# Building the query-side gate-bias rows for the packed forgetting-attention scores on the Pool engine, and their ordering with the DMA that packs the query halves

A Trainium2 kernel in raw Bass, reviewed for correctness before it was run.

## The reference

~~~python
import jax, jax.numpy as jnp
from jax import lax
import numpy as np
import math
D_MODEL = 1024
BATCH = 1
SEQ = 512
DEPTH = 1
D_MIX = D_MODEL
C_CONV = D_MIX // 2
C_POOL = D_MIX - C_CONV
CONV_HEADS = 8
CONV_WIDTH = 31
POOL_WINDOWS = (2, 4, 8, 16)
N_POOL_GROUPS = len(POOL_WINDOWS)
POOL_GROUP = C_POOL // N_POOL_GROUPS
D_IN = 2 * C_CONV + C_POOL
D_FF = ((8 * D_MODEL // 3 + 255) // 256) * 256
RMS_EPS = 1e-6
LN_EPS = 1e-5
def rmsnorm(x, g):
    xf = x.astype(jnp.float32)
    y = xf * lax.rsqrt(jnp.mean(xf * xf, axis=-1, keepdims=True) + RMS_EPS)
    return (y * g.astype(jnp.float32)).astype(x.dtype)
def layernorm(x, g, b):
    xf = x.astype(jnp.float32)
    mu = jnp.mean(xf, axis=-1, keepdims=True)
    var = jnp.mean(jnp.square(xf - mu), axis=-1, keepdims=True)
    y = (xf - mu) * lax.rsqrt(var + LN_EPS)
    return (y * g.astype(jnp.float32) + b.astype(jnp.float32)).astype(x.dtype)
def conformer_conv_group(a, gate, w_dw, b_dw, ln_g, ln_b):
    u = a * jax.nn.sigmoid(gate)
    k = w_dw.astype(u.dtype)[:, None, :]
    v = lax.conv_general_dilated(
        u, k, window_strides=(1,), padding=[(CONV_WIDTH - 1, 0)],
        dimension_numbers=("NWC", "WIO", "NWC"),
        feature_group_count=C_CONV) + b_dw.astype(u.dtype)
    v = layernorm(v, ln_g, ln_b)
    return jax.nn.silu(v)
def multiscale_pool_group(p, w_pool, s_pool):
    seq = p.shape[1]
    pos = jnp.arange(seq)
    outs = []
    for i, w in enumerate(POOL_WINDOWS):
        seg = p[..., i * POOL_GROUP:(i + 1) * POOL_GROUP].astype(jnp.float32)
        cs = jnp.cumsum(seg, axis=1)
        lag = jnp.pad(cs, ((0, 0), (w, 0), (0, 0)))[:, :seq]
        cnt = jnp.minimum(pos + 1, w).astype(jnp.float32)[None, :, None]
        y = ((cs - lag) / cnt - seg).astype(p.dtype)
        outs.append(jnp.einsum("bsg,gh->bsh", y, w_pool[i]))
    return jnp.concatenate(outs, axis=-1) * s_pool
def swiglu(x, w_gate, w_up, w_down):
    return (jax.nn.silu(x @ w_gate) * (x @ w_up)) @ w_down
def first_inputs(seed: int = 0) -> dict:
    key = jax.random.key(seed)
    ks = jax.random.split(key, 20)
    f = jnp.float32
    n = lambda k, s, sc: jax.random.normal(k, s, f) * sc
    return {
        "x": jax.random.normal(ks[0], (BATCH, SEQ, D_MODEL), f),
        "g_mix": 1.0 + n(ks[1], (DEPTH, D_MODEL), 0.05),
        "w_in": n(ks[2], (DEPTH, D_MODEL, D_IN), D_MODEL ** -0.5),
        "b_in": n(ks[3], (DEPTH, D_IN), 0.02),
        "w_dw": n(ks[4], (DEPTH, CONV_WIDTH, C_CONV), CONV_WIDTH ** -0.5),
        "b_dw": n(ks[5], (DEPTH, C_CONV), 0.02),
        "ln_g": 1.0 + n(ks[6], (DEPTH, C_CONV), 0.05),
        "ln_b": n(ks[7], (DEPTH, C_CONV), 0.02),
        "w_pool": n(ks[8], (DEPTH, N_POOL_GROUPS, POOL_GROUP, POOL_GROUP), POOL_GROUP ** -0.5),
        "s_pool": 1.0 + n(ks[9], (DEPTH, C_POOL), 0.1),
        "w_out": n(ks[10], (DEPTH, D_MIX, D_MODEL), D_MIX ** -0.5),
        "g_ffn": 1.0 + n(ks[11], (DEPTH, D_MODEL), 0.05),
        "w_gate": n(ks[12], (DEPTH, D_MODEL, D_FF), D_MODEL ** -0.5),
        "w_up": n(ks[13], (DEPTH, D_MODEL, D_FF), D_MODEL ** -0.5),
        "w_down": n(ks[14], (DEPTH, D_FF, D_MODEL), D_FF ** -0.5),
        "g_final": 1.0 + n(ks[15], (D_MODEL,), 0.05),
    }
def first_block(x, g_mix, w_in, b_in, w_dw, b_dw, ln_g, ln_b, w_pool, s_pool,
              w_out, g_ffn, w_gate, w_up, w_down, g_final):
    h = x
    for l in range(DEPTH):
        xn = rmsnorm(h, g_mix[l])
        z = xn @ w_in[l] + b_in[l]
        a = z[..., :C_CONV]
        gate = z[..., C_CONV:2 * C_CONV]
        p = z[..., 2 * C_CONV:]
        y_conv = conformer_conv_group(a, gate, w_dw[l], b_dw[l], ln_g[l], ln_b[l])
        y_pool = multiscale_pool_group(p, w_pool[l], s_pool[l])
        y = jnp.concatenate([y_conv, y_pool], axis=-1)
        h = h + y @ w_out[l]
        h = h + swiglu(rmsnorm(h, g_ffn[l]), w_gate[l], w_up[l], w_down[l])
    return rmsnorm(h, g_final)
DEPTH_2 = 2
CHUNK = 64
Q_BLOCK = 128
N_A_LAYERS = DEPTH_2 // 2
N_B_LAYERS = DEPTH_2 - N_A_LAYERS
HEAD_DIM = 64
FOX_HEADS = D_MODEL // HEAD_DIM
DIFF_HEADS = D_MODEL // (2 * HEAD_DIM)
DIFF_V_DIM = 2 * HEAD_DIM
D_FF_2 = 2816
CONV_WIDTH_2 = 3
ROPE_THETA = 10000.0
RMS_EPS_2 = 1e-5
DN_ALPHA = (2 * DEPTH_2) ** 0.25
DN_BETA = (8 * DEPTH_2) ** -0.25
def _layer_norm(x, g, b):
    xf = x.astype(jnp.float32)
    mu = jnp.mean(xf, axis=-1, keepdims=True)
    var = jnp.mean(jnp.square(xf - mu), axis=-1, keepdims=True)
    y = (xf - mu) * lax.rsqrt(var + LN_EPS)
    return (y * g.astype(jnp.float32) + b.astype(jnp.float32)).astype(x.dtype)
def _rope_tables(seq_len):
    inv_freq = 1.0 / (ROPE_THETA ** (jnp.arange(0, HEAD_DIM, 2, dtype=jnp.float32) / HEAD_DIM))
    ang = jnp.arange(seq_len, dtype=jnp.float32)[:, None] * inv_freq[None, :]
    return jnp.cos(ang), jnp.sin(ang)
def _apply_rope(t, cos, sin):
    half = t.shape[-1] // 2
    t1, t2 = t[..., :half], t[..., half:]
    c = cos.astype(t.dtype)
    s = sin.astype(t.dtype)
    return jnp.concatenate([t1 * c - t2 * s, t2 * c + t1 * s], axis=-1)
def _heads(t, n_heads, d):
    b, s, _ = t.shape
    return t.reshape(b, s, n_heads, d).transpose(0, 2, 1, 3)
def _merge_blocks(o):
    nb, b, h, qb, dv = o.shape
    return o.transpose(1, 0, 3, 2, 4).reshape(b, nb * qb, h * dv)
def _fox_attention(x, w_in, b_f, w_out):
    b, s, d = x.shape
    proj = x @ w_in
    q = _heads(proj[..., :d], FOX_HEADS, HEAD_DIM)
    k = _heads(proj[..., d:2 * d], FOX_HEADS, HEAD_DIM)
    v = _heads(proj[..., 2 * d:3 * d], FOX_HEADS, HEAD_DIM)
    f_logit = proj[..., 3 * d:].astype(jnp.float32) + b_f.astype(jnp.float32)
    c = jnp.cumsum(jax.nn.log_sigmoid(f_logit), axis=1).transpose(0, 2, 1)
    scale = HEAD_DIM ** -0.5
    kpos = jnp.arange(s)
    def block(i):
        start = i * Q_BLOCK
        qb = lax.dynamic_slice_in_dim(q, start, Q_BLOCK, axis=2)
        cb = lax.dynamic_slice_in_dim(c, start, Q_BLOCK, axis=2)
        logits = jnp.einsum('bhqd,bhkd->bhqk', qb, k).astype(jnp.float32) * scale
        logits = logits + cb[..., :, None] - c[..., None, :]
        qpos = start + jnp.arange(Q_BLOCK)
        mask = kpos[None, :] <= qpos[:, None]
        p = jax.nn.softmax(jnp.where(mask, logits, -jnp.inf), axis=-1).astype(v.dtype)
        return jnp.einsum('bhqk,bhkd->bhqd', p, v)
    o = lax.map(block, jnp.arange(s // Q_BLOCK))
    return _merge_blocks(o) @ w_out
def _shared_kv(x, w_kv, cos, sin):
    b, s, _ = x.shape
    kw = 2 * DIFF_HEADS * HEAD_DIM
    proj = x @ w_kv
    k = proj[..., :kw].reshape(b, s, 2, DIFF_HEADS, HEAD_DIM).transpose(2, 0, 3, 1, 4)
    k1 = _apply_rope(k[0], cos, sin)
    k2 = _apply_rope(k[1], cos, sin)
    v = _heads(proj[..., kw:], DIFF_HEADS, DIFF_V_DIM)
    return k1, k2, v
def _diff_attention(x, k1, k2, v, w_q, lam_p, subln_g, w_out, lambda_init, cos, sin):
    b, s, _ = x.shape
    qp = (x @ w_q).reshape(b, s, 2, DIFF_HEADS, HEAD_DIM).transpose(2, 0, 3, 1, 4)
    q1 = _apply_rope(qp[0], cos, sin)
    q2 = _apply_rope(qp[1], cos, sin)
    lp = lam_p.astype(jnp.float32)
    lam = jnp.exp(jnp.sum(lp[0] * lp[1])) - jnp.exp(jnp.sum(lp[2] * lp[3])) + lambda_init
    scale = HEAD_DIM ** -0.5
    kpos = jnp.arange(s)
    def block(i):
        start = i * Q_BLOCK
        qb1 = lax.dynamic_slice_in_dim(q1, start, Q_BLOCK, axis=2)
        qb2 = lax.dynamic_slice_in_dim(q2, start, Q_BLOCK, axis=2)
        qpos = start + jnp.arange(Q_BLOCK)
        mask = kpos[None, :] < ((qpos // CHUNK) + 1)[:, None] * CHUNK
        s1 = jnp.einsum('bhqd,bhkd->bhqk', qb1, k1).astype(jnp.float32) * scale
        s2 = jnp.einsum('bhqd,bhkd->bhqk', qb2, k2).astype(jnp.float32) * scale
        p1 = jax.nn.softmax(jnp.where(mask, s1, -jnp.inf), axis=-1)
        p2 = jax.nn.softmax(jnp.where(mask, s2, -jnp.inf), axis=-1)
        a = (p1 - lam * p2).astype(v.dtype)
        return jnp.einsum('bhqk,bhkd->bhqd', a, v)
    o = lax.map(block, jnp.arange(s // Q_BLOCK)).astype(jnp.float32)
    o = o * lax.rsqrt(jnp.mean(jnp.square(o), axis=-1, keepdims=True) + RMS_EPS_2)
    o = (o * subln_g.astype(jnp.float32) * (1.0 - lambda_init)).astype(x.dtype)
    return _merge_blocks(o) @ w_out
def _conv_ffn(x, w_in, conv_w, conv_b, w_out):
    s = x.shape[1]
    u = x @ w_in
    up = jnp.pad(u, ((0, 0), (CONV_WIDTH_2 - 1, 0), (0, 0)))
    u = sum(conv_w[j] * up[:, j:j + s] for j in range(CONV_WIDTH_2)) + conv_b
    g, val = u[..., :D_FF_2], u[..., D_FF_2:]
    return (jax.nn.silu(g) * val) @ w_out
def second_inputs(seed: int = 0) -> dict:
    key = jax.random.key(seed)
    ks = jax.random.split(key, 20)
    d = D_MODEL
    f32 = jnp.float32
    nrm = lambda k, shape, sc: jax.random.normal(k, shape, f32) * sc
    return {
        'x': jax.random.normal(ks[0], (BATCH, SEQ, d), f32),
        'a_w_in': nrm(ks[1], (N_A_LAYERS, d, 3 * d + FOX_HEADS), d ** -0.5),
        'a_b_f': jax.random.uniform(ks[2], (N_A_LAYERS, FOX_HEADS), f32, 1.0, 6.0),
        'a_w_out': nrm(ks[3], (N_A_LAYERS, d, d), DN_BETA * d ** -0.5),
        'kv_w': nrm(ks[4], (d, 2 * DIFF_HEADS * HEAD_DIM + DIFF_HEADS * DIFF_V_DIM), d ** -0.5),
        'b_w_q': nrm(ks[5], (N_B_LAYERS, d, 2 * DIFF_HEADS * HEAD_DIM), d ** -0.5),
        'b_lambda': nrm(ks[6], (N_B_LAYERS, 4, HEAD_DIM), 0.1),
        'b_subln_g': 1.0 + nrm(ks[7], (N_B_LAYERS, DIFF_V_DIM), 0.02),
        'b_w_out': nrm(ks[8], (N_B_LAYERS, DIFF_HEADS * DIFF_V_DIM, d), DN_BETA * d ** -0.5),
        'ffn_w_in': nrm(ks[9], (DEPTH_2, d, 2 * D_FF_2), d ** -0.5),
        'ffn_conv_w': nrm(ks[10], (DEPTH_2, CONV_WIDTH_2, 2 * D_FF_2), CONV_WIDTH_2 ** -0.5),
        'ffn_conv_b': nrm(ks[11], (DEPTH_2, 2 * D_FF_2), 0.02),
        'ffn_w_out': nrm(ks[12], (DEPTH_2, D_FF_2, d), DN_BETA * D_FF_2 ** -0.5),
        'ln_attn_g': 1.0 + nrm(ks[13], (DEPTH_2, d), 0.02),
        'ln_attn_b': nrm(ks[14], (DEPTH_2, d), 0.02),
        'ln_ffn_g': 1.0 + nrm(ks[15], (DEPTH_2, d), 0.02),
        'ln_ffn_b': nrm(ks[16], (DEPTH_2, d), 0.02),
    }
def second_block(x, a_w_in, a_b_f, a_w_out, kv_w, b_w_q, b_lambda, b_subln_g, b_w_out,
              ffn_w_in, ffn_conv_w, ffn_conv_b, ffn_w_out,
              ln_attn_g, ln_attn_b, ln_ffn_g, ln_ffn_b):
    cos, sin = _rope_tables(x.shape[1])
    k1 = k2 = v = None
    for layer in range(DEPTH_2):
        if layer < N_A_LAYERS:
            h = _fox_attention(x, a_w_in[layer], a_b_f[layer], a_w_out[layer])
        else:
            j = layer - N_A_LAYERS
            lambda_init = 0.8 - 0.6 * math.exp(-0.3 * layer)
            h = _diff_attention(x, k1, k2, v, b_w_q[j], b_lambda[j], b_subln_g[j], b_w_out[j],
                                lambda_init, cos, sin)
        x = _layer_norm(DN_ALPHA * x + h, ln_attn_g[layer], ln_attn_b[layer])
        f = _conv_ffn(x, ffn_w_in[layer], ffn_conv_w[layer], ffn_conv_b[layer], ffn_w_out[layer])
        x = _layer_norm(DN_ALPHA * x + f, ln_ffn_g[layer], ln_ffn_b[layer])
        if layer == N_A_LAYERS - 1:
            k1, k2, v = _shared_kv(x, kv_w, cos, sin)
    return x
def setup_inputs(seed=0):
    out = dict(first_inputs(seed))
    for name, value in second_inputs(seed + 1).items():
        if name != "x":
            out[name + "_2"] = value
    return out
def reference(
    x, g_mix, w_in, b_in, w_dw, b_dw, ln_g, ln_b, w_pool, s_pool, w_out, g_ffn, w_gate, w_up,
    w_down, g_final, a_w_in_2, a_b_f_2, a_w_out_2, kv_w_2, b_w_q_2, b_lambda_2, b_subln_g_2,
    b_w_out_2, ffn_w_in_2, ffn_conv_w_2, ffn_conv_b_2, ffn_w_out_2, ln_attn_g_2, ln_attn_b_2,
    ln_ffn_g_2, ln_ffn_b_2,
):
    x = first_block(
        x, g_mix, w_in, b_in, w_dw, b_dw, ln_g, ln_b, w_pool, s_pool, w_out, g_ffn, w_gate,
        w_up, w_down, g_final,
    )
    return second_block(
        x, a_w_in_2, a_b_f_2, a_w_out_2, kv_w_2, b_w_q_2, b_lambda_2, b_subln_g_2, b_w_out_2,
        ffn_w_in_2, ffn_conv_w_2, ffn_conv_b_2, ffn_w_out_2, ln_attn_g_2, ln_attn_b_2,
        ln_ffn_g_2, ln_ffn_b_2,
    )
_drawn_inputs = setup_inputs
def setup_inputs(seed=0):
    import zlib
    import numpy as np
    out = dict(_drawn_inputs(seed))
    spreads = {}
    factors = {'b_in': 5.846, 'ln_b': 5.491, 'b_subln_g_2': 8.0, 'ffn_conv_b_2': 6.331}
    for name, (base, spread) in spreads.items():
        noise = np.random.default_rng([zlib.crc32(name.encode()), seed]).standard_normal(out[name].shape)
        drawn = base * np.exp(spread * noise) if base else spread * noise
        out[name] = __import__('jax').numpy.asarray(drawn.astype(out[name].dtype))
    for name, factor in factors.items():
        out[name] = (out[name] * factor).astype(out[name].dtype)
    return out
~~~

## The kernel before

This version failed with a data race:

~~~text
RaceCondition: Serialization hazard (Pool instruction with Q7 core 4 reading SBUF partitions 64-79 then Pool instruction with Q7 core 0 reading SBUF partitions 64-79): the earlier instruction is Pool instruction #329 and engine Pool is only synchronized with Pool instructions through #327 when the current instruction issues; two Q7 cores both reading, or both writing, the same 16 SBUF partitions at the same time can corrupt data and hang the Pool engine (seen on trn2 hardware). Make the Pool engine wait for the earlier instruction's completion before it issues the current one.
Earlier instruction:
I-1134 :  PL TensorTensor wait:S[w_hi]>=R[Pool_tmp_1131] out=[dt.float32r@WL_set+256:[[2048, 128], [1, 256]]] in=[dt.float32@raw_set+2304:[[4096, 128], [1, 256]], dt.float32@WH_set+256:[[2048, 128], [1, 256]]] op=AluOpType.subtract  update:S[w_lo]++1
Current instruction:
I-1135 :  PL TensorCopy out=[dt.float32r@QB_set+131072:[[2048, 64], [1, 1024]]] in=[dt.float32@hot_set:R[Pool_tmp_1142][[16, 64], [1, 2], [0, 512]]]  update:S[bias_in]++1
~~~

Parts that the change does not touch are left out, as marked.

~~~python
from contextlib import ExitStack, contextmanager
import numpy as np
import concourse.bass as bass
from concourse import mybir
P = 128
S = 512
D = 1024
DT = D // P
QT = S // P
C_CONV = 512
CT = C_CONV // P
TAPS = 31
WINDOWS = (2, 4, 8, 16)
PAD = 16
D_FF = 2816
FT = D_FF // P
HEAD = 64
FOX_HEADS = D // HEAD
CHUNK = 64
RMS_EPS, LN_EPS, SUB_EPS = 1e-6, 1e-5, 1e-5
ALPHA = 4.0 ** 0.25
LAMBDA_INIT = 0.8 - 0.6 * float(np.exp(-0.3))
MASKED = -1.0e30
UNITS = DT
UNIT = (8, 8, 4, 4)
LN_EXP_SET = 6
DOWN = (6, 6, 5, 5)
# ... lines 28 to 31 left out
ALU = mybir.AluOpType
ACT = mybir.ActivationFunctionType
AX_X = mybir.AxisListType.X
OPEN = 1
RAW = 4
SPLIT = 2
STAGES = {}
# ... lines 39 to 45 left out
IN_ORDER = [("gate", 0), ("value", 0), ("pool", 0), ("pool", 1), ("gate", 1), ("value", 1),
            ("gate", 3), ("value", 3), ("gate", 2), ("value", 2), ("pool", 2), ("pool", 3)]
PE_TILE = 3
X_LOADS = 4
FOX_STEPS = (2,) * 12
DIFF_STEPS = (2, 2, 2, 2, 2, 2, 2, 2, 1, 3, 3, 1)
DIAG_CHUNK = 8
NORMS = ["x", "conv", "out", "down0", "out1", "down1", "out2", "down2"]
NORM = [0, 2, 3, 4, 5, 6, 7]
CENTRED = [NORMS.index(x) for x in ("conv", "out1", "down1", "out2", "down2")]
LAST_TURN = [STAGES[x][1] + DT if x in STAGES else None for x in NORMS]
SIZES = {"down0": 2 * DOWN, "down1": 2 * DOWN, "down2": 2 * DOWN}
# ... lines 58 to 64 left out
ROWS_OF = [_row, TAPS * CT, 2 * 44, 2 * 44, 2 * 44, 2 * 44]
# ... lines 66 to 106 left out
def two_blocks(nc, A, out):
    ctx = ExitStack()
    with ctx:
        def sb(name, shape, dt=F32, stack=None):
            return (stack or ctx).enter_context(nc.sbuf_tensor(name, shape, dt))
        def pb(name, dt=F32):
            return ctx.enter_context(nc.psum_tensor(name, [P, 512], dt))
        def sem(name):
            return ctx.enter_context(nc.semaphore(name))
# ... lines 116 to 118 left out
        XH = sb("XH", [P, DT, S], F32R)
        XL = sb("XL", [P, DT, S], F32R)
        raw = sb("raw", [P, RAW, DT, P])
        WH = sb("WH", [P, SPLIT, DT, P], F32R)
        WL = sb("WL", [P, SPLIT, DT, P], F32R)
        par = sb("par", [P, 6 * P])
        ident = sb("ident", [P, P])
        ones = sb("ones", [P, P])
        identr = sb("identr", [P, P], F32R)
# ... lines 128 to 136 left out
        xin = sb("xin", [P, QT, D], stack=first)
        prow = sb("prow", [P, 6, P], stack=first)
        upad = sb("upad", [P, CT, TAPS - 1 + S], stack=first)
        sig = sb("sig", [P, 2, S], stack=first)
        vconv = sb("vconv", [P, CT, S], stack=first)
        ppad = sb("ppad", [P, CT, PAD + S], stack=first)
        psums = sb("psums", [P, 2, PAD + S], stack=first)
        ypool = sb("ypool", [P, CT, S], stack=first)
        wpool = sb("wpool", [P, CT, P], stack=first)
        mixp = sb("mixp", [P, 2, S], stack=first)
        tap_h = sb("tap_h", [P, TAPS], F32R, stack=first)
        tap_l = sb("tap_l", [P, TAPS], stack=first)
        dg_h = sb("dg_h", [P, TAPS, P], F32R, stack=first)
        dg_l = sb("dg_l", [P, TAPS, P], F32R, stack=first)
        u_h = sb("u_h", [P, TAPS - 1 + S], F32R, stack=first)
        u_l = sb("u_l", [P, TAPS - 1 + S], F32R, stack=first)
        cnts = sb("cnts", [P, PAD], stack=first)
        icnt = sb("icnt", [P, PAD], stack=first)
        first.close()
        ffn = ExitStack()
        HH = sb("HH", [P, FT, S], F32R, stack=ffn)
        HL = sb("HL", [P, FT, S], F32R, stack=ffn)
        act_g = sb("act_g", [P, 2, S], stack=ffn)
        hid = sb("hid", [P, 2, S], stack=ffn)
        ffn.close()
        att = ExitStack()
        VH = sb("VH", [P, 2, S], F32R, stack=att)
        VL = sb("VL", [P, 2, S], F32R, stack=att)
        PTH = sb("PTH", [P, 2, QT, S], F32R, stack=att)
        PTL = sb("PTL", [P, 2, QT, S], F32R, stack=att)
        OH = sb("OH", [P, DT, S], F32R, stack=att)
        OL = sb("OL", [P, DT, S], F32R, stack=att)
        pmap = sb("pmap", [P, 4, S], stack=att)
        fox = ExitStack()
        wf = sb("wf", [P, DT, FOX_HEADS], stack=fox)
        hot = sb("hot", [P, FOX_HEADS], stack=fox)
        QX = sb("QX", [P, 2, 2, S], F32R, stack=fox)
        QB = sb("QB", [P, 2, 2, S], F32R, stack=fox)
        KX = sb("KX", [P, 2, S], F32R, stack=fox)
        KB = sb("KB", [P, 2, S], F32R, stack=fox)
        fox.close()
        dif = ExitStack()
        QKH = sb("QKH", [P, 2, 2, S], F32R, stack=dif)
        QKL = sb("QKL", [P, 2, 2, S], F32R, stack=dif)
        rope = sb("rope", [P, 2, S], stack=dif)
        lamr = sb("lamr", [1, 4 * HEAD], stack=dif)
        dif.close()
        att.close()
        vt = work[:, 0, :]
        rot = work[:, 1, :]
        qk = work[:, 2, :]
        osb = work[:, 3, :]
        osq = work[:, 4, :]
        CC = work[:, 5, :].bitcast(F32R)
        back = ExitStack()
        yout = sb("yout", [P, 2 * QT, S], stack=back)
        back.close()
        lam_row = [small[0:1, 40:42], small[0:1, 42:44], small[0:1, 44:45]]
        bank = [pb("bank0"), pb("bank1")]
        sc = [pb("score0"), pb("score1")]
        tb = [pb("turned0"), pb("turned1")]
        ob = [pb("attended0"), pb("attended1")]
        y_bank = tb + ob + bank + sc
        x_in = sems("x_in", X_LOADS)
        rows0_in = sem("rows0_in")
        par_in = sem("par_in")
        small_in = sem("small_in")
        wf_in = sem("wf_in")
        rope_in = sem("rope_in")
        w_landed = sems("w_landed", RAW)
        first_map = sem("first_map")
# ... lines 208 to 246 left out
        hot_ready = sem("hot_ready")
        bias_in = sem("bias_in")
        q_packed, k_packed = sem("q_packed"), sem("k_packed")
        hid_ready = sems("hid_ready", 2)
# ... lines 251 to 281 left out
        def ff_par(layer, what, n):
            return par[:, bass.ds(n + ((2 + 2 * layer + what // 2) * P + (what % 2) * 44), 1)]
        def cols(w):
            return w.rearrange("(k p) n -> p k n", p=P)
# ... lines 286 to 294 left out
        def halves(kt):
            return slice(0, kt - kt // 2), slice(kt - kt // 2, kt)
        def at(u):
            return bass.ds(u.n(), 1)
        def weave_units(Fori, part):
            part(Nth(0), None)
# ... lines 301 to 307 left out
        def _(sp):
            def load(g, src, kt=DT):
                if not (isinstance(g.it, int) and g.base < RAW):
                    sp.wait_ge(w_lo, g.times(2).n(2 * (1 - RAW)))
                sp.dma_start(raw[:, g.slot(RAW), 0:kt, 0:src.shape[2]], src).then_inc(w_landed[g.slot(RAW)], 16)
            def stage(name, times, per, source):
                with sp.Fori(0, times) as it:
                    for j in range(per):
                        load(Nth(STAGES[name][0] + j, it, per), *source(it, j))
            xv = A["x"][0].rearrange("(q p) d -> p q d", p=P)
            for i in range(X_LOADS):
                c = slice(i * D // X_LOADS, (i + 1) * D // X_LOADS)
                sp.dma_start(xin[:, :, c], xv[:, :, c]).then_inc(x_in[i], 16)
            def load_in(n):
                kind, c = IN_ORDER[n]
                c += {"gate": CT, "value": 0, "pool": 2 * CT}[kind]
                load(Nth(n), w_in[:, :, c * P:(c + 1) * P])
            def rows(i, r, src, signal):
                n = src.shape[0]
                sp.dma_start(prow[r:r + n, i, :], src).then_inc(signal, 16)
            load_in(0)
            load_in(1)
# ... lines 330 to 339 left out
            for layer in range(2):
# ... lines 341 to 344 left out
                rows(3 + 2 * layer, 44, A["ffn_conv_b_2"][layer].rearrange("(c p) -> c p", p=P), par_in)
            sp.dma_start(wpool[:, :, :], A["w_pool"][0].rearrange("i g h -> g i h")).then_inc(small_in, 16)
            for n in range(4, 12):
                load_in(n)
            def tiles(w, first=0):
                def source(it, j):
                    return (w[:, :, bass.ds(it * 4 * P + (first + j) * P, P)],)
                return source
            def pairs(wa, wb, first_b=0):
                def source(it, j):
                    return ((wa, wb)[j % 2][:, :, bass.ds(it * 2 * P + (j // 2 + (first_b if j % 2 else 0)) * P, P)],)
                return source
            def down(w):
                def source(it, j):
                    k0, kt = sum(DOWN[:j % 4]), DOWN[j % 4]
                    return (w[:, k0:k0 + kt, bass.ds(it * 2 * P + j // 4 * P, P)], kt)
                return source
            stage("out", 2, 4, tiles(w_out0))
            stage("gu0", FT // 2, 4, pairs(w_gate, w_up))
            stage("down0", DT // 2, 8, down(downs[0]))
            def units(name, wq, wk, wv):
                with sp.Fori(0, UNITS) as it:
                    for j in range(4):
                        g = Nth(STAGES[name][0] + j, it, 4)
                        if j < 2 and name == "qkv2":
                            src = (wq, wk)[j]
                            sp.wait_ge(w_lo, g.times(2).n(2 * (1 - RAW)))
                            sp.dma_start(raw[:, g.slot(RAW), :, 0:HEAD],
                                         src[:, :, bass.ds(it * HEAD, HEAD)]).then_inc(first_map, 16)
                            sp.wait_ge(first_map, it * 32 + 16 * (j + 1))
                            sp.dma_start(raw[:, g.slot(RAW), :, HEAD:P],
                                         src[:, :, bass.ds(it * HEAD + D // 2, HEAD)]).then_inc(w_landed[g.slot(RAW)], 16)
                        elif j < 2:
                            load(g, (wq, wk)[j][:, :, bass.ds(it * P, P)])
                        else:
                            load(g, wv[:, 4 * (j - 2):4 * (j - 1), bass.ds(it * P, P)], 4)
            def pack_q(u):
                sp.wait_ge(qk_hi, 4 * u + 2)
                sp.dma_start(QB[0:HEAD, u % 2, :, :].bitcast(F32), QX[0:HEAD, u % 2, :, :].bitcast(F32)).then_inc(q_packed, 16)
            def pack_k(u):
                sp.wait_ge(qk_hi, 4 * u + 4)
                sp.dma_start(KX[HEAD:P, :, :].bitcast(F32), KB[0:HEAD, :, :].bitcast(F32)).then_inc(k_packed, 16)
            def fox_load(u, j):
                g = Nth(STAGES["qkv1"][0] + 4 * u + j)
                c = j if j < 2 else 2
                src = a_in[:, :, c * D + u * P:c * D + (u + 1) * P]
                if j < 2:
                    load(g, src)
                else:
                    load(g, src[:, 4 * (j - 2):4 * (j - 1), :], 4)
            for n in range(4 * UNITS + 8):
                u, j = divmod(n - 6, 4)
                if 0 <= u < UNITS and j == 0:
                    pack_q(u)
                if 0 <= u < UNITS and j == 1:
                    pack_k(u)
                if n < 4 * UNITS:
                    fox_load(*divmod(n, 4))
                else:
                    c = n - 4 * UNITS
                    load(Nth(STAGES["out1"][0] + c), a_out[:, :, c * P:(c + 1) * P])
            stage("gu1", FT // 2, 4, pairs(ff_in[0], ff_in[0], FT))
            stage("down1", DT // 2, 8, down(downs[1]))
            units("qkv2", b_q, kv_w[:, :, 0:D], kv_w[:, :, D:2 * D])
            stage("out2", 2, 4, tiles(b_out))
            stage("gu2", FT // 2, 4, pairs(ff_in[1], ff_in[1], FT))
            stage("down2", DT // 2, 8, down(downs[2]))
            ov = out[0].rearrange("(q p) d -> p q d", p=P)
            for n in range(2 * QT):
                half, q = n // QT, n % QT
                sp.wait_ge(y_copied[n % 2], n // 2 + 1)
                sp.dma_start(ov[:, q, half * S:(half + 1) * S], yout[:, n, :]).then_inc(y_out, 16)
            sp.wait_ge(y_out, 16 * 2 * QT)
        @block.gpsimd
        def _(pool):
            own = Chain(pool, gv)
            def low(g, kt=DT):
                s = g.slot(SPLIT)
                for half in range(2):
                    ks = halves(kt)[half]
                    pool.wait_ge(w_hi, g.times(2).n(half + 1))
                    pool.tensor_tensor(WL[:, s, ks, :], raw[:, g.slot(RAW), ks, :], WH[:, s, ks, :].bitcast(F32),
                                       ALU.subtract).then_inc(w_lo, 1)
            pool.memset(ident[:, :], 0.0).then_inc(consts, 1)
            pool.memset(ones[:, :], 1.0).then_inc(consts, 1)
            pool.wait_ge(consts, 1)
            pool.affine_select(out=ident[:, :], in_=ident[:, :], compare_op=ALU.not_equal, fill=1.0,
                               base=0, pattern=[[-1, P]], channel_multiplier=1).then_inc(consts, 1)
            for c in range(CT):
# ... lines 434 to 444 left out
            pool.memset(masks[0:CHUNK, 1, CHUNK:P].bitcast(F32), MASKED).then_inc(consts, 1)
            pool.tensor_copy(identr[:, :], ident[:, :]).then_inc(consts, 1)
            for n, q in enumerate(slots):
                pool.memset(small[:, 64 + n:65 + n], 0.0).then_inc(q, OPEN)
# ... lines 449 to 468 left out
            for n in range(12):
# ... lines 470 to 472 left out
                if 2 <= n < 6:
                    for a in [(n - 2) * DIAG_CHUNK]:
                        k = min(DIAG_CHUNK, TAPS - a)
                        pool.tensor_tensor(dg_l[:, a:a + k, :], ident[:, :].unsqueeze(1).broadcast_to([P, k, P]),
                                           tap_l[:, a:a + k].unsqueeze(2).broadcast_to([P, k, P]), ALU.mult).then_inc(diag_l, 1)
                if n == 5:
                    pool.wait_ge(cv_n, 1)
                if n == 6:
                    pooled(0)
                if n == 8:
                    pooled(1)
                if n == 10:
                    pool.wait_ge(u_hi, 1)
                    pool.tensor_tensor(u_l[:, :], upad[:, PE_TILE, :], u_h[:, :].bitcast(F32), ALU.subtract).then_inc(u_lo, 1)
            pooled(2)
            pooled(3)
            for i in range(CT):
                pool.wait_ge(pool_hi, i + 1)
                pool.tensor_tensor(XL[:, CT + i, :], mixp[:, i % 2, :], XH[:, CT + i, :].bitcast(F32),
                                   ALU.subtract).then_inc(pool_lo, 1)
            for c in range(CT):
                pool.wait_ge(cv_hi, c + 1)
                pool.tensor_tensor(XL[:, c, :], vconv[:, c, :], XH[:, c, :].bitcast(F32),
                                   ALU.subtract).then_inc(cv_lo, 1)
            def lows(name, times, per):
                with pool.Fori(0, times) as it:
                    for j, kt in enumerate(loop_with_sizes(name, per)):
                        low(Nth(STAGES[name][0] + j + 2, it, per), kt)
            def lows_of_hidden(name, layer):
                with pool.Fori(0, FT // 2) as it:
                    for j in range(2):
                        low(Nth(STAGES[name][0] + 2 * j + 2, it, 4))
                        low(Nth(STAGES[name][0] + 2 * j + 3, it, 4))
                        h = Nth(FT * layer + j, it, 2)
                        pool.wait_ge(h_hi, h.n(1))
                        pool.tensor_tensor(HL[:, bass.ds(it * 2 + j, 1), :], hid[:, j:j + 1, :],
                                           HH[:, bass.ds(it * 2 + j, 1), :].bitcast(F32), ALU.subtract).then_inc(h_lo[j], 1)
            lows("out", 2, 4)
            lows_of_x(1, lambda t: ring[t % 4])
            lows_of_hidden("gu0", 0)
            lows("down0", DT // 2, 8)
            lows_of_x(2, lambda t: xres[:, t, :])
            pool.wait_ge(hot_ready, 1)
            with pool.Fori(0, UNITS // 2) as it:
                for c in range(2):
                    u = Nth(c, it, 2)
                    for j in range(4):
                        low(u.times(4, STAGES["qkv1"][0] + j + 2), (UNIT[2:] + UNIT[:2])[j])
                        if j == 0:
                            pool.tensor_copy(QB[HEAD:P, c, :, :], hot[HEAD:P, bass.ds(it * 4 + 2 * c, 2)].unsqueeze(2).broadcast_to(
                                [HEAD, 2, S])).then_inc(bias_in, 1)
            lows("out1", 2, 4)
            lows_of_x(3, lambda t: xres[:, t, :])
            lows_of_hidden("gu1", 1)
            lows("down1", DT // 2, 8)
            lows_of_x(4, lambda t: xres[:, t, :])
            def sub_low(u):
                pool.wait_ge(sub_hi, u.n(1))
                pool.tensor_tensor(OL[:, at(u), :], osb[:, :].rearrange("p (a s) -> p a s", a=1),
                                   OH[:, at(u), :].bitcast(F32), ALU.subtract).then_inc(sub_lo, 1)
            def unit_lows(iu, au):
                for j in range(4):
                    if iu is not None:
                        low(iu.times(4, STAGES["qkv2"][0] + j + 2), (UNIT[2:] + UNIT[:2])[j])
                    if j == 0 and au is not None and not (isinstance(au.it, int) and au.base == 0):
                        sub_low(au + -1)
                    if j < 2 and iu is not None:
                        pool.wait_ge(qk_hi, iu.times(2, 2 * UNITS + j).n(1))
                        pool.tensor_tensor(QKL[:, iu.slot(2), j, :], qk[:, :], QKH[:, iu.slot(2), j, :].bitcast(F32),
                                           ALU.subtract).then_inc(qk_lo, 1)
            weave_units(pool.Fori, unit_lows)
            sub_low(Nth(UNITS - 1))
            lows("out2", 2, 4)
            lows_of_x(5, lambda t: xres[:, t, :])
            lows_of_hidden("gu2", 2)
            lows("down2", DT // 2 - 1, 8)
            for j, kt in enumerate(loop_with_sizes("down2", 8)[:6]):
                low(Nth(STAGES["down2"][0] + 8 * (DT // 2 - 1) + j + 2), kt)
        @block.tensor
        def _(pe):
            def product(out_, wh, wl, xh, xl, start, stop):
                pe.matmul(out_, wh, xl, start=start, stop=False)
                pe.matmul(out_, wh, xh, start=False, stop=False)
                return pe.matmul(out_, wl, xh, start=False, stop=stop)
            def step(g, b, hi, lo, k0, k, kt, start, stop):
                if k == 0:
# ... lines 559 to 612 left out
            def stats(n, ready):
# ... lines 614 to 623 left out
                def widen(to, numbers):
                    for q in range(QT):
                        mm = pe.transpose(to[:, q * P:(q + 1) * P], numbers[:, q:q + 1].broadcast_to([P, P]), ident[:, :])
                    return mm
                pe.wait_ge(rstd_ready, n + 1)
# ... lines 629 to 635 left out
            for t in range(DT):
# ... lines 637 to 639 left out
                for q in range(QT):
                    mm = pe.transpose(bank[t % 2][:, q * P:(q + 1) * P], xin[:, q, t * P:(t + 1) * P], ident[:, :])
                mm.then_inc(turned_x, 1)
            def turn_rows(i):
                n = ROWS_OF[i]
                return pe.transpose(turned_rows(i), prow[0:n, i, :], ident[0:n, 0:n])
            pe.wait_ge(rows0_in, 16 * len(ROWS0))
            turn_rows(0).then_inc(turned_par, 1)
# ... lines 648 to 677 left out
            for k in range(DT):
                pe.wait_ge(xn_ready, 2 * DT + k + 1)
                mm = pe.matmul(ob[0][0:FOX_HEADS, :], wf[:, k, :], xres[:, k, :], start=(k == 0), stop=(k == DT - 1))
            mm.then_inc(gate_done, 1)
            def unit_steps(name, u):
# ... lines 683 to 698 left out
            def turn_v(name, u):
                pe.wait_ge(bank_read[0], u.times(4, STAGES[name][1] + 2).round(2, 1))
                bank_free(u.times(4, STAGES[name][1] + 3))
                for q in range(QT):
                    mm = pe.transpose(bank[1][:, q * P:(q + 1) * P], vt[:, q * P:(q + 1) * P], ident[:, :])
                mm.then_inc(v_turned, 1)
            def score(n, used, slot, rows, i):
                c = n % 2
                q, k = slice(i * P, (i + 1) * P), slice(0, (i + 1) * P)
                pe.wait_ge(ex[c], used.n() + OPEN)
                pe.matmul(sc[c][:, k], QKH[rows, slot, 0, q], QKL[rows, slot, 1, k], start=True, stop=False)
# ... lines 710 to 712 left out
            def score_packed(n, used, slot, i):
                c, e = n % 2, n % 2
                q, k = slice(i * P, (i + 1) * P), slice(0, (i + 1) * P)
                pe.wait_ge(ex[c], used.n() + OPEN)
                pe.matmul(sc[c][:, k], QX[:, slot, e, q], KX[:, e, k], start=True, stop=False)
                pe.matmul(sc[c][:, k], QB[:, slot, e, q], KB[:, e, k], start=False, stop=False)
                pe.matmul(sc[c][:, q], identr[:, :], masks[:, 0, :], start=False, stop=True).then_inc(s_done[c], 1)
            def turn_map(b, used, src, i):
                pe.wait_ge(pn[b], used.n(1))
                pe.wait_ge(pt_l[b], used.n() + OPEN)
                for j in range(i + 1):
                    mm = pe.transpose(tb[b][:, j * P:(j + 1) * P], src[:, j * P:(j + 1) * P], ident[:, :])
                mm.then_inc(t_done[b], 1)
            def attend(e, slot, turn):
# ... lines 727 to 747 left out
            def fox_slot(u):
                slot = u.slot(2)
                def work_of(sl):
                    if sl == 1:
                        turn_v("qkv1", u)
                    if sl < 8:
                        if sl == 0:
                            pe.wait_ge(bias_in, u.n(1))
                            pe.wait_ge(q_packed, u.times(16).n(16))
                            pe.wait_ge(k_packed, u.times(16).n(16))
# ... lines 758 to 789 left out
            def diff_slot(u):
                slot = u.slot(2)
                first = 4 * UNITS
                def work_of(sl):
# ... lines 794 to 797 left out
                    if sl < 8:
                        if sl == 0:
                            pe.wait_ge(qk_lo, u.times(2, 2).n() + OPEN)
                        rows = slice(HEAD * (sl % 2), HEAD * (sl % 2) + HEAD)
                        score(sl, u.times(4, first + sl // 2), slot, rows, sl // 2)
                    if sl in (3, 5, 7, 9):
# ... lines 804 to 835 left out
            for n in range(2 * QT):
                half, q = n // QT, n % QT
                pe.wait_ge(x_hi, DT * 6 + QT * (half + 1))
                for k in range(4):
                    mm = pe.transpose(y_bank[n][:, k * P:(k + 1) * P], xres[:, 4 * half + k, q * P:(q + 1) * P], ident[:, :])
                mm.then_inc(y_turned, 1)
        @block.scalar
        def _(act):
# ... lines 844 to 885 left out
            for n, (kind, c) in enumerate(IN_ORDER):
# ... lines 887 to 900 left out
                if 3 <= n < 7:
                    act.wait_ge(taps_split, 2)
                    for j in range((n - 3) * DIAG_CHUNK, min((n - 2) * DIAG_CHUNK, TAPS)):
                        act.activation(dg_h[:, j, :], ident[:, :], ACT.Copy,
                                       scale=tap_h[:, j:j + 1].bitcast(F32)).then_inc(diag_h, 1)
                if n == 10:
# ... lines 907 to 925 left out
            def hidden_hi(it, j, name):
                act.wait_ge(bank_read[1], Nth(STAGES[name][1] + 2 * j + 1, it, 4).round(2, 1))
                act.activation(HH[:, bass.ds(it * 2 + j, 1), :], hid[:, j:j + 1, :], ACT.Copy).then_inc(h_hi, 1)
            warm(ACT.Silu)
            with act.Fori(0, FT // 2) as it:
# ... lines 931 to 939 left out
            act.wait_ge(item_done, STAGES["qkv1"][0])
            act.dma_start(wf[:, :, :], a_in[:, :, 3 * D:3 * D + FOX_HEADS]).then_inc(wf_in, 16)
            act.dma_start(small[0:FOX_HEADS, 48:49], A["a_b_f_2"].rearrange("o h -> h o")).then_inc(wf_in, 16)
            norm_rms(2, lambda t: xres[:, t, :])
            act.add_instruction(mybir.InstLoadActFuncSet(name=nc.get_next_instruction_name(), act_func_set_id=LN_EXP_SET,
                                                         engine=mybir.EngineType.Activation, ins=[], outs=[]))
            act.wait_ge(gate_a, 1)
            act.activation(tmp[1][0:FOX_HEADS, :], tmp[1][0:FOX_HEADS, :], ACT.Exp).then_inc(gate_b, 1)
            act.wait_ge(gate_b, 1)
            act.activation(tmp[1][0:FOX_HEADS, :], tmp[1][0:FOX_HEADS, :], ACT.Ln, bias=1.0).then_inc(gate_b, 1)
            def exps(n, used):
                c, k = n % 2, (n // 2 + 1) * P
# ... lines 952 to 966 left out
            SLOT_OF_ITEM = (4, 8, 10, 12)
            def fox_part(iu, au):
                for sl in range(13):
                    if au is not None:
# ... lines 971 to 977 left out
                        if sl >= 11:
                            e = sl - 11
                            r = slice(HEAD * e, HEAD * e + HEAD)
                            act.wait_ge(o_done[e], au.n(1))
                            act.activation(OH[r, at(au), :], ob[e][r, :].rearrange("p (a s) -> p a s", a=1), ACT.Copy).then_inc(o_hi, 1)
                    if iu is not None and sl in SLOT_OF_ITEM:
                        j = SLOT_OF_ITEM.index(sl)
                        if j < 2:
                            act.wait_ge(item_done, iu.times(4, STAGES["qkv1"][0] + j + 1).n())
                            for e in range(2):
                                act.activation(KB[0:HEAD, e, :] if j else QX[0:HEAD, iu.slot(2), e, :],
                                               bank[j][HEAD * e:HEAD * e + HEAD, :], ACT.Copy,
                                               scale=1.0 if j else HEAD ** -0.5).then_inc(qk_hi, 1)
                        if j == 3:
                            value_out("qkv1", iu)
# ... lines 993 to 997 left out
            def conv_hidden(name, layer):
                warm(ACT.Silu)
                with act.Fori(0, FT // 2) as it:
                    for j in range(2):
# ... lines 1002 to 1014 left out
                        act.wait_ge(hid_ready[j], Nth(FT * (layer - 1) + j, it, 2).round(2, 1) + OPEN)
                        act.activation(HH[:, bass.ds(it * 2 + j, 1), :], hid[:, j:j + 1, :], ACT.Copy).then_inc(h_hi, 1)
            conv_hidden("gu1", 1)
            highs("down1", DT // 2, 8)
# ... lines 1019 to 1091 left out
        def _(dve):
# ... lines 1093 to 1219 left out
            def residual(name, m, items_of_tile, factor, centred):
                def tile(it, j, final=False):
                    last = Nth(STAGES[name][0] + (j + 1) * items_of_tile - 1, it, 2 * items_of_tile)
                    u = Nth(STAGES[name][1] + j, it, 2)
                    r = xres[:, bass.ds(it * 2 + j, 1), :]
                    dve.wait_ge(item_done, last.n(1))
                    dve.scalar_tensor_tensor(out=r, in0=r, scalar=factor, in1=bank[j][:, :].rearrange("p (a s) -> p a s", a=1),
                                             op0=ALU.mult, op1=ALU.add).then_inc(bank_read[j], 1)
                    dve.wait_ge(bank_read[j], u.round(2, 1))
                    dve.wait_ge(sum_tiles, Nth(DT * m + j, it, 2).n())
                    if final:
                        if centred:
                            dve.tensor_tensor(ssum, ssum, xres[:, DT - 1, :], ALU.add).then_inc(plain_sums, 1)
                        dve.wait_ge(last_squared, m)
                        dve.tensor_tensor(ssq, ssq, tmp[1], ALU.add).then_inc(sum_tiles, 1)
                        return
                    if centred:
                        own.did(dve.tensor_tensor(work[:, 2:3, :], work[:, 2:3, :], r, ALU.add))
                    own.link(dve.tensor_tensor(work[:, 0:1, :], r, r, ALU.mult))
                    dve.tensor_tensor(ssq, ssq, tmp[0], ALU.add).then_inc(sum_tiles, 1)
                with own.loop(DT // 2 - 1, (2 if centred else 1) * 2) as it:
                    for j in range(2):
                        tile(it, j)
                tile(DT // 2 - 1, 0)
                tile(DT // 2 - 1, 1, True)
            residual("out", 1, 1, 1.0, False)
            norm(1, "g_ffn", False, False)
            with dve.Fori(0, FT // 2) as it:
                for j in range(2):
                    g, u = Nth(STAGES["gu0"][0] + 2 * j + 1, it, 4), Nth(STAGES["gu0"][1] + 2 * j, it, 4)
                    dve.wait_ge(item_done, g.n(1))
                    dve.wait_ge(bank_read[0], u.round(2, 1))
                    dve.wait_ge(h_lo[j], Nth(j, it, 2).round(2) + OPEN)
                    dve.tensor_tensor(hid[:, j, :], bank[1][:, :], act_g[:, j, :], ALU.mult).then_inc(bank_read[1], 1)
            residual("down0", 2, len(DOWN), 1.0, False)
            norm(2, "g_final", False, True)
            dve.tensor_tensor(hot[HEAD:P, :], ident[HEAD:P, HEAD:HEAD + FOX_HEADS], ident[HEAD:P, HEAD + 32:HEAD + 32 + FOX_HEADS],
                              ALU.add).then_inc(hot_ready, 1)
            dve.wait_ge(gate_done, 1)
            z, e = tmp[0][0:FOX_HEADS, :], tmp[1][0:FOX_HEADS, :]
            own.link(dve.tensor_scalar(z, ob[0][0:FOX_HEADS, :], small[0:FOX_HEADS, 48:49], None, ALU.add))
            dve.scalar_tensor_tensor(out=e, in0=z, scalar=-1.0, in1=z, op0=ALU.mult, op1=ALU.min).then_inc(gate_a, 1)
            own.link(dve.tensor_scalar(z, z, 0.0, None, ALU.min))
            dve.wait_ge(gate_b, 2)
            own.link(dve.tensor_tensor(e, e, z, ALU.subtract))
            own.link(dve.memset(osq[0:FOX_HEADS, :], 1.0))
            own.link(dve.tensor_tensor_scan(z, osq[0:FOX_HEADS, :], e, 0.0, ALU.mult, ALU.add))
            own.did(dve.tensor_copy(CC[0:FOX_HEADS, :], z))
            own.link(dve.memset(KB[HEAD:P, :, :].bitcast(F32), 0.0))
            for e in range(2):
                dve.tensor_copy(KB[HEAD:HEAD + FOX_HEADS, e, :], z).then_inc(cc_ready, 1)
                dve.tensor_tensor(KB[HEAD + 32:HEAD + 32 + FOX_HEADS, e, :], z, CC[0:FOX_HEADS, :].bitcast(F32),
                                  ALU.subtract).then_inc(cc_ready, 1)
            dve.wait_ge(cc_ready, 4)
            def row_max(n, used):
                c = n % 2
                dve.wait_ge(s_done[c], used.n(1))
                dve.tensor_reduce(small[:, n % 4:n % 4 + 1], sc[c][:, 0:(n // 2 + 1) * P], AX_X, ALU.max, negate=True).then_inc(mx[c], 1)
            def map_lo(b, used, head, i):
                dve.wait_ge(pt_h[b], used.n(1))
                dve.tensor_tensor(PTL[:, head, 0:i + 1, i * P:(i + 1) * P],
                                  tb[b][:, 0:(i + 1) * P].rearrange("p (j q) -> p j q", q=P),
                                  PTH[:, head, 0:i + 1, i * P:(i + 1) * P].bitcast(F32), ALU.subtract).then_inc(pt_l[b], 1)
            def value_lo(layer, u):
                dve.wait_ge(v_hi, u.n(layer * UNITS + 1))
                dve.tensor_tensor(VL[:, u.slot(2), :], bank[1][:, :], VH[:, u.slot(2), :].bitcast(F32), ALU.subtract).then_inc(bank_read[1], 1)
            def fox_part(iu, au):
                for sl in range(13):
                    if au is not None:
                        if sl == 2:
                            value_lo(0, au)
                        if sl < 8:
# ... lines 1292 to 1302 left out
                        if sl >= 11:
                            e = sl - 11
                            r = slice(HEAD * e, HEAD * e + HEAD)
                            dve.wait_ge(o_hi, au.times(2, e).n(1))
                            dve.tensor_tensor(OL[r, at(au), :], ob[e][r, :].rearrange("p (a s) -> p a s", a=1),
                                              OH[r, at(au), :].bitcast(F32), ALU.subtract).then_inc(o_read[e], 1)
                    if iu is not None and sl in (4, 8):
                        j = sl // 4 - 1
                        for e in range(2):
                            dve.wait_ge(qk_hi, iu.times(4, 2 * j + e).n(1))
                            h = KB[0:HEAD, e, :] if j else QX[0:HEAD, iu.slot(2), e, :]
                            ins = dve.scalar_tensor_tensor(
                                out=KX[0:HEAD, e, :] if j else QX[HEAD:P, iu.slot(2), e, :], in0=bank[j][HEAD * e:HEAD * e + HEAD, :],
                                scalar=1.0 if j else HEAD ** -0.5, in1=h.bitcast(F32), op0=ALU.mult, op1=ALU.subtract)
                            if e:
                                ins.then_inc(bank_read[j], 1)
# ... lines 1319 to 1342 left out
            def make_lambda():
                for k in range(2):
                    own.link(dve.tensor_tensor(lamr[:, 2 * k * HEAD:(2 * k + 1) * HEAD], lamr[:, 2 * k * HEAD:(2 * k + 1) * HEAD],
                                               lamr[:, (2 * k + 1) * HEAD:(2 * k + 2) * HEAD], ALU.mult))
                    ins = dve.tensor_reduce(lam_row[0][:, k:k + 1], lamr[:, 2 * k * HEAD:(2 * k + 1) * HEAD], AX_X, ALU.add)
                    if k == 0:
                        own.link(ins)
# ... lines 1350 to 1361 left out
            def diff_part(iu, au):
                first = 4 * UNITS
                for sl in range(13):
# ... lines 1365 to 1385 left out
                    if iu is not None and sl in (5, 9):
                        j = (sl - 5) // 4
                        scale = 1.0 if j else HEAD ** -0.5
                        dve.wait_ge(rot_ready, iu.times(8, 4 * j).n(4))
                        dve.wait_ge(qk_lo, iu.times(2, j).n() + OPEN)
# ... lines 1391 to 1411 left out
TAP_LOADS = 1 + 8
CONSTS = 3 + 2 * CT + 2 + PAD + 1 + 3
def rope_tables():
    inv = (1.0 / (np.float32(10000.0) ** (np.arange(0, HEAD, 2, dtype=np.float32) / np.float32(HEAD)))).astype(np.float32)
    ang = (np.arange(S, dtype=np.float32)[None, :] * inv[:, None]).astype(np.float32)
    cos, sin = np.cos(ang).astype(np.float32), np.sin(ang).astype(np.float32)
    return np.stack([np.concatenate([cos, cos, cos, cos]), np.concatenate([-sin, sin, -sin, sin])])
NAMES = ["x", "g_mix", "w_in", "b_in", "w_dw", "b_dw", "ln_g", "ln_b", "w_pool", "s_pool", "w_out", "g_ffn",
# ... lines 1420 to 1422 left out
def kernel(**inputs):
# ... lines 1424 to 1428 left out
    dram = {name: nc.dram_tensor(f"in_{name}", a.shape, mybir.dt.from_np(a.dtype), kind="ExternalInput").ap()
            for name, a in arrays.items()}
    out = nc.dram_tensor("y", (1, S, D), F32, kind="ExternalOutput").ap()
# ... lines 1432 to 1435 left out
~~~

## The change

The Pool copy that expands the per-head selector into `QB` now covers all 128 partitions, so every Pool instruction in this stage gives each Q7 core the same 16 partitions. `hot` gets two spare columns and is now written at full height, and its rows below `HEAD` are zero. The bias rows are built one unit ahead: unit 0 before the loop, and unit u+1 after the third weight-low step of unit u, when the slot's old scores are finished. Because the copy now also writes `QB[0:HEAD]`, the SP packing DMA first waits on `bias_in`.

~~~diff
--- before.py
+++ after.py
@@ -168,9 +168,9 @@
         OL = sb("OL", [P, DT, S], F32R, stack=att)
         pmap = sb("pmap", [P, 4, S], stack=att)
         fox = ExitStack()
         wf = sb("wf", [P, DT, FOX_HEADS], stack=fox)
-        hot = sb("hot", [P, FOX_HEADS], stack=fox)
+        hot = sb("hot", [P, FOX_HEADS + 2], stack=fox)
         QX = sb("QX", [P, 2, 2, S], F32R, stack=fox)
         QB = sb("QB", [P, 2, 2, S], F32R, stack=fox)
         KX = sb("KX", [P, 2, S], F32R, stack=fox)
         KB = sb("KB", [P, 2, S], F32R, stack=fox)
@@ -378,8 +378,9 @@
                             load(g, (wq, wk)[j][:, :, bass.ds(it * P, P)])
                         else:
                             load(g, wv[:, 4 * (j - 2):4 * (j - 1), bass.ds(it * P, P)], 4)
             def pack_q(u):
+                sp.wait_ge(bias_in, u + 1)
                 sp.wait_ge(qk_hi, 4 * u + 2)
                 sp.dma_start(QB[0:HEAD, u % 2, :, :].bitcast(F32), QX[0:HEAD, u % 2, :, :].bitcast(F32)).then_inc(q_packed, 16)
             def pack_k(u):
                 sp.wait_ge(qk_hi, 4 * u + 4)
@@ -511,17 +512,19 @@
             lows_of_x(1, lambda t: ring[t % 4])
             lows_of_hidden("gu0", 0)
             lows("down0", DT // 2, 8)
             lows_of_x(2, lambda t: xres[:, t, :])
+            def bias_rows(slot, heads):
+                pool.tensor_copy(QB[:, slot, :, :], hot[:, heads].unsqueeze(2).broadcast_to([P, 2, S])).then_inc(bias_in, 1)
             pool.wait_ge(hot_ready, 1)
+            bias_rows(0, slice(0, 2))
             with pool.Fori(0, UNITS // 2) as it:
                 for c in range(2):
                     u = Nth(c, it, 2)
                     for j in range(4):
                         low(u.times(4, STAGES["qkv1"][0] + j + 2), (UNIT[2:] + UNIT[:2])[j])
-                        if j == 0:
-                            pool.tensor_copy(QB[HEAD:P, c, :, :], hot[HEAD:P, bass.ds(it * 4 + 2 * c, 2)].unsqueeze(2).broadcast_to(
-                                [HEAD, 2, S])).then_inc(bias_in, 1)
+                        if j == 2:
+                            bias_rows(1 - c, bass.ds(it * 4 + 2 * c + 2, 2))
             lows("out1", 2, 4)
             lows_of_x(3, lambda t: xres[:, t, :])
             lows_of_hidden("gu1", 1)
             lows("down1", DT // 2, 8)
@@ -1252,9 +1255,9 @@
                     dve.wait_ge(h_lo[j], Nth(j, it, 2).round(2) + OPEN)
                     dve.tensor_tensor(hid[:, j, :], bank[1][:, :], act_g[:, j, :], ALU.mult).then_inc(bank_read[1], 1)
             residual("down0", 2, len(DOWN), 1.0, False)
             norm(2, "g_final", False, True)
-            dve.tensor_tensor(hot[HEAD:P, :], ident[HEAD:P, HEAD:HEAD + FOX_HEADS], ident[HEAD:P, HEAD + 32:HEAD + 32 + FOX_HEADS],
+            dve.tensor_tensor(hot[:, :], ident[:, HEAD:HEAD + FOX_HEADS + 2], ident[:, HEAD + 32:HEAD + 32 + FOX_HEADS + 2],
                               ALU.add).then_inc(hot_ready, 1)
             dve.wait_ge(gate_done, 1)
             z, e = tmp[0][0:FOX_HEADS, :], tmp[1][0:FOX_HEADS, :]
             own.link(dve.tensor_scalar(z, ob[0][0:FOX_HEADS, :], small[0:FOX_HEADS, 48:49], None, ALU.add))
~~~

## The check

The check is the build for the chip, then a run in the instruction-level simulator with its race detector on. The run must end, and the outputs must be finite and agree with the reference within bounds. The ways it can end:

A. it passes
B. a data race: two accesses to the same memory (SBUF, PSUM or DRAM) that nothing orders, a PSUM bank conflict among them
C. a semaphore race: a wait that different increments can meet, or an increment or clear that is not ordered with a wait and can change what the wait sees
D. deadlock or hang: instructions wait on each other for ever, whether the build finds the cycle, the simulator stops, or the run times out
E. NaN or inf turns up in an output or on the way
F. wrong values: finite, but they differ from the reference by more than the check allows
G. a read of memory that was never written or still holds another tile's data, or an access out of bounds
H. the build refuses the kernel: no space, an operand or instruction that the hardware rules do not allow, or a check of the builder such as low-precision accumulation
I. the chip stops the program with an error

## The review, before the run

**Q7 hazard.** The old copy ran on partitions 64-127, so core 0 read partitions that core 4 had just used. `bias_rows` now reads `hot[:, heads]` and writes `QB[:, slot, :, :]` on all 128 partitions, as `low` does. The Trainium skill's "GPSIMD Engine Reference" gives core k partitions 16k to 16k+15, so the cores line up. Closed.

**`hot`.** DVE adds `ident` columns 64:82 and 96:114, inside 128. Row 64+h and row 96+h select head h, and rows 0-63 are zero. The last slice is `it * 4 + 2 * c + 2` = 16, so 16:18 fits in 18 columns. The final copy (a ninth unit) is never used. Eight more bytes per partition should fit, though the whole allocation is not visible.

**`QB[0:HEAD]`.** Pool writes zeros, then the SP DMA writes the query highs. `sp.wait_ge(bias_in, u + 1)` matches the (u+1)-th increment, since one precedes the loop. PE waits for `q_packed` at 16u+16. Ordered.

**`QB` slot reuse.** `bias_rows` for u+1 overwrites the slot of u-1.
- It follows `low` of item 4u+4. That item's WH slot requires item 4u+2 done.
- Items take 8, 8, 4, 4 steps at two per slot, so item 4u+2 ends in slot 9. The scores of u-1 occupy slots 0-7 and come earlier on PE.
- PE has also waited for that slot's packing DMA. Safe.

**Deadlock.** `pack_q(u)` needs bias u, which needs item 4u loaded and item 4u-2 done. SP issues that load before reaching `pack_q(u)`. No cycle. `bias_in` ends at 9.

**Aliasing.** `QB` overlays the tail of the ffn buffers. `hot_ready` comes after `residual("down0", ...)` and `norm(2, ...)`, so the gu0/down0 users have finished. Later ffn writers follow Pool through `w_lo` and PE.

**Numerics.** QX·KX carries the two cross terms. QB·KB carries high times high plus the bias -c[k], split in two. The algebra is right.

**`qk_hi` over both attention layers.** The earlier run stopped inside the first attention, so later code still needs counting.
- In the fox part, ACT increments inside `for e in range(2)` for both j: four per unit, 32 over eight units. `pack_q` (4u+2), `pack_k` (4u+4) and DVE's `iu.times(4, 2 * j + e).n(1)` agree.
- In the second attention, Pool uses `pool.wait_ge(qk_hi, iu.times(2, 2 * UNITS + j).n(1))`, which is 2u + 16 + j + 1. This runs from 17 (u=0, j=0) to 32 (u=7, j=1).
- The count is already 32 when that layer begins, so all sixteen waits are met at once. The base fits two increments per fox unit; four per unit needs `4 * UNITS`.

Pool then runs `QKL = qk - QKH` with nothing in that wait tying it to the DVE write of `qk` or the write of `QKH`. DVE's `qk_lo` wait only protects the previous use of `qk`; for u=0, j=0 the `OPEN` credit satisfies it.

The one possible rescue is the preceding `low` of item 4u+j+2. It waits for `w_hi`, which proves item 4u+j done. `qk` is computed after that, once `rot_ready` arrives. `w_hi` would cover it only if ACT made those weight highs after `QKH` for the same j. That order is hidden, but for j=1 it would hold back weights PE needs in slot 10, so it is unlikely. The expected report is Pool's read of `qk` or `QKH` in `unit_lows` against the unordered DVE or ACT write. If the simulator objects first to old bytes in `QKH`, the class would be G.

Least trusted: the `qk_hi` wait in `unit_lows`. The changed bias path itself looks sound.

A 15%, B 69%, C 3%, D 3%, E 1%, F 4%, G 3%, H 2%, I 0%

Forecast: B.

## The result

The version failed with a data race.

~~~text
RaceCondition: Single-core race (core 0)
READ(work) without proper synchronization with prior op WRITE(work) which is DVE instruction #809, but this READ is only synchronized with DVE instructions through #806.
Prior Instruction I-9278 : DVE TensorScalarPtr wait:S[qk_lo]>=1 out=[dt.float32@work_set+1024:[[3072, 128], [1, 512]]] in=[dt.float32@bank0_set:[[512, 128], [1, 512]], 0.125, dt.float32@rope_set:[[1024, 128], [1, 512]]] op0=AluOpType.mult reverse0=False op1=AluOpType.mult reverse1=False apply_transpose=False is_tensor_scalar_addr=False is_scalar_tensor_tensor=True is_tensor_tensor_scan=False negate_second_output=False  update:S[bank_read0]++1
Current Instruction I-1438 :  PL TensorTensor wait:S[qk_hi]>=17 out=[dt.float32r@QKL_set:[[2048, 128], [1, 512]]] in=[dt.float32@work_set+1024:[[3072, 128], [1, 512]], dt.float32@QKH_set:[[2048, 128], [1, 512]]] op=AluOpType.subtract  update:S[qk_lo]++1
~~~

## The repair

A later version passed the same check. Against the failing version:

~~~diff
--- before.py
+++ after.py
@@ -534,19 +534,19 @@
                 pool.tensor_tensor(OL[:, at(u), :], osb[:, :].rearrange("p (a s) -> p a s", a=1),
                                    OH[:, at(u), :].bitcast(F32), ALU.subtract).then_inc(sub_lo, 1)
             def unit_lows(iu, au):
                 for j in range(4):
                     if iu is not None:
                         low(iu.times(4, STAGES["qkv2"][0] + j + 2), (UNIT[2:] + UNIT[:2])[j])
                     if j == 0 and au is not None and not (isinstance(au.it, int) and au.base == 0):
                         sub_low(au + -1)
                     if j < 2 and iu is not None:
-                        pool.wait_ge(qk_hi, iu.times(2, 2 * UNITS + j).n(1))
+                        pool.wait_ge(qk_hi, iu.times(2, 4 * UNITS + j).n(1))
                         pool.tensor_tensor(QKL[:, iu.slot(2), j, :], qk[:, :], QKH[:, iu.slot(2), j, :].bitcast(F32),
                                            ALU.subtract).then_inc(qk_lo, 1)
             weave_units(pool.Fori, unit_lows)
             sub_low(Nth(UNITS - 1))
             lows("out2", 2, 4)
             lows_of_x(5, lambda t: xres[:, t, :])
             lows_of_hidden("gu2", 2)
             lows("down2", DT // 2 - 1, 8)
             for j, kt in enumerate(loop_with_sizes("down2", 8)[:6]):
~~~

## Why

**The fault.** The line is in `unit_lows`, on Pool, and the change did not touch it:

`pool.wait_ge(qk_hi, iu.times(2, 2 * UNITS + j).n(1))`

With `UNITS` = 8 it asks for 2u + 16 + j + 1. The peeled first unit comes from `part(Nth(0), None)`, so u = 0 and j = 0 give 17. The tool prints that constant: `wait:S[qk_hi]>=17`, on the subtract that writes `QKL_set` at offset 0 (slot 0, j = 0).

`qk_hi` is shared by both attention layers and never starts again from zero in the printed code. In the first attention, ACT runs `for e in range(2)` for each of two values of j, and each activation ends in `.then_inc(qk_hi, 1)`. That is four per unit and 32 over eight units. `pack_q` (4u + 2), `pack_k` (4u + 4) and DVE's `iu.times(4, 2 * j + e).n(1)` all count this way. The Pool wait in the second attention still assumes two per unit, hence a base of 16.

When the second attention begins the count can already be 32. The Pool thresholds there run from 17 to 32 (u = 7, j = 1), so none of the sixteen waits holds for an increment of the second attention.

**The message.** On DVE, instruction I-9278 writes `work_set+1024`. That is `qk`, since `qk = work[:, 2, :]` and 2 × 512 = 1024. It waits on `qk_lo` >= 1, which is `iu.times(2, j).n() + OPEN` at u = 0, j = 0; that wait guards only the previous use of the buffer. On Pool, I-1438 reads the same bytes. The one wait on it was met by the first attention's increments. The Pool read is therefore ordered only after DVE instruction #806, and the write is #809.

The preceding `low` waits for `w_hi`, but the tool's limit of #806 shows that whatever order it gives does not reach this write.

**The repair.** Its single line puts `4 * UNITS + j` in place of `2 * UNITS + j`. The thresholds become 33 + 2u + j, from 33 to 48, so each wait needs an increment made in the second attention. If ACT raises `qk_hi` when it has written `QKH` from `qk`, that increment follows the DVE writes of `qk` and the write of `QKH`. That ACT line is left out; the stride of two per unit and the passing run support it. This is a cure of the missing order, not a way to quiet the checker.

**What has nothing to do with it.** The change under review (the full-height `hot`, `bias_rows`, the `bias_in` wait in `pack_q`) stays as it is in the version that passed. It removed the Q7 hazard that had stopped the earlier run. The stale base was already in that earlier version, which stopped before this point.

**Not settled.** Whether the Pool read would also have met stale `QKH` is not reported. Nor is it shown which wait gave Pool its order up to #806.

## On a chip

Yes, harm is possible: Pool could subtract from an unfinished `qk` or an old `QKH`, write wrong low parts into `QKL`, and raise `qk_lo`, which releases DVE to reuse `qk` and PE to score. The Trainium skill's "Trainium Architecture — The Big Picture" says that engines run independently and that unsynchronised access to the same memory is a real hazard. Whether the timing on a chip would actually lose this race was not run.

## The review in hindsight

The review was right, in class and in place. The deciding step was to keep counting past the changed lines, because the earlier run had stopped inside the first attention. It set four increments per unit (32 in all) against a wait that runs "from 17 (u=0, j=0) to 32 (u=7, j=1)". The tool then printed `qk_hi` >= 17 and a Pool read of `work` against a DVE write.

It also closed the changed path with numbers, and the later version passed with that path unchanged.

One step was thinner than the rest. The possible rescue through `w_hi` was called unlikely with an argument for j = 1 only, while the report came for j = 0. For j = 0 the review gave no argument beyond the hidden order; the run settled it.

## What to carry to other kernels

When one semaphore runs on through two phases, a wait in the later phase that is meant for an increment of that phase must have as its base all that the semaphore already holds by then: the earlier phase's real total and any opening credit. If the number of increments per trip is four in one phase, check each constant elsewhere that still assumes two. A base that is too small does not block the wait: it can pass on an earlier increment (here all sixteen could), and the order it was meant to give is lost. When a repair lets a run get past its first failure, recount the untouched waits beyond that point, since the run that stopped there did not test them.
